# A change to a kernel

A Trainium2 kernel in Tile. Each change is traced through the code before it is run; then its result is given, and at the end why.

## The inputs

From the reference program:

~~~python
D_MODEL = 1024
BATCH = 1
SEQ = 256
DEPTH = 1
CHUNK = 64
N_META = 16
D_MIX = D_MODEL
A_WIDTH = D_MIX // 2
A_HEAD_DIM = 64
A_HEADS = A_WIDTH // (2 * A_HEAD_DIM)
B_WIDTH = D_MIX - A_WIDTH
B_KEY_DIM = 128
B_VAL_DIM = 128
B_HEADS = B_WIDTH // B_VAL_DIM
ROPE_THETA = 10000.0
Q_BLOCK = 128
A_QK = A_HEADS * 2 * A_HEAD_DIM
A_V = A_HEADS * 2 * A_HEAD_DIM
B_QF = B_HEADS * B_KEY_DIM
B_IG = B_HEADS * B_VAL_DIM
IN_SPLITS = (A_QK, A_QK, A_V, B_QF, B_QF, B_IG, B_IG)
D_IN = A_QK * 2 + A_V + B_QF * 2 + B_IG * 2
N_EXPERTS = 32
TOP_K = 4
D_EXPERT = D_MODEL
SWIGLU_ALPHA = 1.702
SWIGLU_LIMIT = 7.0
EXPERT_BLOCK = 256
DEEPNORM_ALPHA = (2 * DEPTH) ** 0.25
DEEPNORM_BETA = (8 * DEPTH) ** -0.25
LN_EPS = 1e-5
RMS_EPS = 1e-5
kernel_name = 'hybrid_diffattn_hgrn2_moe_block'
_drawn_inputs = setup_inputs
def setup_inputs(seed: int = 0) -> dict:
    key = jax.random.key(seed)
    ks = jax.random.split(key, 24)
    f32 = jnp.float32
    nrm = lambda k, s: jax.random.normal(k, s, f32)
    return {
        'x': nrm(ks[0], (BATCH, SEQ, D_MODEL)),
        'meta_tokens': nrm(ks[1], (N_META, D_MODEL)),
        'ln_emb_g': 1.0 + 0.02 * nrm(ks[2], (D_MODEL,)),
        'ln_emb_b': 0.02 * nrm(ks[3], (D_MODEL,)),
        'w_in': nrm(ks[4], (DEPTH, D_MODEL, D_IN)) * D_MODEL ** -0.5,
        'lambda_q1': 0.1 * nrm(ks[5], (DEPTH, A_HEAD_DIM)),
        'lambda_k1': 0.1 * nrm(ks[6], (DEPTH, A_HEAD_DIM)),
        'lambda_q2': 0.1 * nrm(ks[7], (DEPTH, A_HEAD_DIM)),
        'lambda_k2': 0.1 * nrm(ks[8], (DEPTH, A_HEAD_DIM)),
        'subln_g': 1.0 + 0.02 * nrm(ks[9], (DEPTH, 2 * A_HEAD_DIM)),
        'hgrn_lb_table': 0.5 * nrm(ks[10], (DEPTH + 1, B_QF)),
        'hgrn_norm_g': 1.0 + 0.02 * nrm(ks[11], (DEPTH, B_VAL_DIM)),
        'w_out': nrm(ks[12], (DEPTH, D_MIX, D_MODEL)) * (D_MIX ** -0.5) * DEEPNORM_BETA,
        'ln1_g': 1.0 + 0.02 * nrm(ks[13], (DEPTH, D_MODEL)),
        'ln1_b': 0.02 * nrm(ks[14], (DEPTH, D_MODEL)),
        'w_router': nrm(ks[15], (DEPTH, D_MODEL, N_EXPERTS)) * D_MODEL ** -0.5,
        'b_router': 0.01 * nrm(ks[16], (DEPTH, N_EXPERTS)),
        'w_gate_up': nrm(ks[17], (DEPTH, N_EXPERTS, D_MODEL, 2 * D_EXPERT)) * D_MODEL ** -0.5,
        'b_gate_up': 0.01 * nrm(ks[18], (DEPTH, N_EXPERTS, 2 * D_EXPERT)),
        'w_down': nrm(ks[19], (DEPTH, N_EXPERTS, D_EXPERT, D_MODEL)) * (D_EXPERT ** -0.5) * DEEPNORM_BETA,
        'b_down': 0.01 * nrm(ks[20], (DEPTH, N_EXPERTS, D_MODEL)),
        'ln2_g': 1.0 + 0.02 * nrm(ks[21], (DEPTH, D_MODEL)),
        'ln2_b': 0.02 * nrm(ks[22], (DEPTH, D_MODEL)),
    }
def setup_inputs(seed=0):
    import zlib
    import numpy as np
    out = dict(_drawn_inputs(seed))
    spreads = {}
    factors = {'lambda_q1': 8.0,
     'subln_g': 3.368,
     'hgrn_lb_table': 2.848,
     'hgrn_norm_g': 4.573,
     'b_router': 3.047,
     'b_gate_up': 8.0,
     'b_down': 8.0,
     'ln2_g': 2.745,
     'ln2_b': 2.828}
    for name, (base, spread) in spreads.items():
        noise = np.random.default_rng([zlib.crc32(name.encode()), seed]).standard_normal(out[name].shape)
        drawn = base * np.exp(spread * noise) if base else spread * noise
        out[name] = jnp.asarray(drawn.astype(out[name].dtype))
    for name, factor in factors.items():
        out[name] = (out[name] * factor).astype(out[name].dtype)
    return out
~~~

## The kernel

This version passes the check below. Parts that the changes do not touch are left out, as marked.

~~~python
import math
from contextlib import ExitStack
import numpy as np
import concourse.bacc as bacc
import concourse.bass as bass
import concourse.tile as tile
from concourse import mybir
from concourse.bass_utils import run_bass_kernel_spmd
F32 = mybir.dt.float32
F32R = mybir.dt.float32r
I32 = mybir.dt.int32
U32 = mybir.dt.uint32
AF = mybir.ActivationFunctionType
OP = mybir.AluOpType
PSUM = mybir.MemoryType.PSUM if hasattr(mybir, "MemoryType") else bass.MemoryType.PSUM
P = 128
D = 1024
T = 256
NM = 16
L = T + NM
NE = 32
SL = 64
KT = D // P
# ... lines 24 to 38 stand in the diff
NC_VEC, NC_VEC0 = 46, 16
STEPS = """
project 0
project 1, split 3, prefetch 1, split 4
project 2, fold 0, split 5
project 3
project 4, fold 1, split 6, split 7
# ... lines 46 to 63 left out
project 23, scores 0 1, split 24, split 25, turn 0 0, scores 1 0
project 24, rope_k 3, scores 1 1, turn 0 1, split 26, split 27
project 25, turn 1 0, scores 2 0, rope_q 3
project 26, turn 1 1, begin 0, scores 2 1, values_a 0, split 28
project 27, values_a 2, out_a 0, scores 3 0, begin 1, turn 2 0, values_a 1, mix 0 0, split 29, out_a 1, scores 3 1
turn 3 0, split 30, turn 2 1, mix 0 1, norm 0, values_a 3, out_a 2, mix 0 2, norm 1, turn 3 1, mix 1 0, split 31
mix 1 1, prefetch 3, norm 2, mix 1 2, out_a 3, mix 1 3, norm 3, split 32, mix 0 3, split 33, split 34, mix 1 4
# ... lines 71 to 78 stand in the diff
    c[:, C_ID:C_ID + P] = np.eye(P)
# ... lines 80 to 92 stand in the diff
    x = np.zeros((P, NC_MIX), np.float32)
    rot = np.zeros((P, P), np.float32)
    for m in range(2):
        for j in range(32):
# ... lines 97 to 103 stand in the diff
    ang = np.concatenate([ang, ang, ang, ang], axis=1).T
    x[:, E_COS:E_COS + L] = np.cos(ang)
    x[:, E_SIN:E_SIN + L] = np.sin(ang)
    for lv, m in enumerate((1, 2, 4, 8, 16)):
        tt = np.arange(P).reshape(-1, 2, m)[:, 1].reshape(-1)
        x[:, E_MSK + lv * 64:E_MSK + lv * 64 + 64] = (
            (i[:, None] // (2 * m) == tt[None, :] // (2 * m)) & ((i[:, None] // m) % 2 == 0))
    return c, x
def build(ctx, tc, x, meta, consts_d, mixc_d, vecs_d, rows_d, win_d, wout_d, wr_d, br_d, bgu_d, bdn_d, wexp_d, out):
    nc = tc.nc
    cpool = ctx.enter_context(tc.tile_pool(name="cpool", bufs=1))
    small = ctx.enter_context(tc.tile_pool(name="small", bufs=2))
    ps = ctx.enter_context(tc.tile_pool(name="ps", bufs=2, space=bass.MemoryType.PSUM))
# ... lines 117 to 122 left out
    ring = ctx.enter_context(tc.tile_pool(name="ring", bufs=RING))
# ... lines 124 to 128 left out
    def t1(name, shape=(P, L), dt=F32):
        return cpool.tile(list(shape), dt, name=name, tag="t1", bufs=T1)
    def t4(name, shape=(P, D), dt=F32):
        return cpool.tile(list(shape), dt, name=name, tag="t4", bufs=T4)
    h = cpool.tile([P, 2, D], F32, name="h")
    con = cpool.tile([P, NC_CONST], F32, name="con")
    vec = cpool.tile([P, NC_VEC], F32, name="vec")
    mixc = pool.tile([P, NC_MIX], F32, name="mixc")
# ... lines 137 to 139 left out
    def fetch(i):
        t = pool.tile([P, 1024], F32, name="wraw", tag="raw", bufs=RAW)
# ... lines 142 to 144 left out
    def split(i):
        raw = wraw.pop(i)
        hi = wpool.tile([P, 1024], F32R, name="whi", tag="hi", bufs=SPL)
        lo = wpool.tile([P, 1024], F32R, name="wlo", tag="lo", bufs=SPL)
        nc.scalar.copy(hi, raw)
        eng = nc.gpsimd if i < 3 or i % 2 else nc.vector
        eng.tensor_tensor(lo, raw, hi.bitcast(F32), op=OP.subtract)
        parts[i] = (hi, lo)
        if i + RAW < 36:
            fetch(i + RAW)
    epst = cpool.tile([P, 1], F32, name="epst")
    nc.vector.memset(epst, EPS)
    warm = small.tile([P, 1], F32, name="warm", bufs=1)
    nc.scalar.activation(warm, epst, AF.Sqrt)
# ... lines 159 to 161 left out
            nc.sync.dma_start(h[:, a, c * 512:(c + 1) * 512], xv[:, a, c * 512:(c + 1) * 512])
    nc.scalar.dma_start(con[:, 0:P], consts_d[:, 0:P])
    nc.scalar.dma_start(vec[:, 0:NC_VEC0], vecs_d[:, 0:NC_VEC0])
    ident = con[:, C_ID:C_ID + P]
    ones = con[:, C_ONE:C_ONE + P]
    for i in range(RAW):
        fetch(i)
# ... lines 169 to 175 stand in the diff
    nc.sync.dma_start(br, br_d)
    def row_bcast(r, name):
        t = t4(name)
        nc.sync.dma_start(t, bass.AP(tensor=rows_d.tensor, offset=rows_d.offset + r * D, ap=[[0, P], [1, D]]))
        return t
    def ln_stats(src, n, nm):
        st = small.tile([P, 2, 6], F32, name="st_" + nm, tag="st", bufs=3)
        for c in range(2):
            nc.vector.bn_stats(st[:n, c, :], src[:, c * 512:(c + 1) * 512])
        mv = small.tile([P, 2], F32, name="mv_" + nm, tag="mv", bufs=3)
        nc.vector.bn_aggr(mv[:n], st[:n])
        sd = small.tile([P, 1], F32, name="sd_" + nm, tag="sd", bufs=3)
        nc.scalar.activation(sd[:n], mv[:n, 1:2], AF.Sqrt, bias=epst[:n], scale=1.0)
        rs = small.tile([P, 1], F32, name="rs_" + nm, tag="rs", bufs=3)
        nc.vector.reciprocal(rs[:n], sd[:n])
# ... lines 191 to 197 left out
    for src, n, c0 in ((hm[:, :], NM, 0), (h[:, 0, :], P, NM), (h[:, 1, :], P, NM + P)):
        mu, rs = ln_stats(src, n, "e")
        nc.vector.tensor_scalar(src, src, mu, rs, op0=OP.subtract, op1=OP.mult)
        for k in range(KT):
            nc.tensor.transpose(tb[k][:, c0:c0 + n], src[:, k * P:(k + 1) * P], ident[:n, :n])
    for k in range(KT):
        h32 = t1("h32")
        nc.scalar.activation(h32, tb[k][:, 0:L], AF.Identity, bias=vec[:, V_EB + k:V_EB + k + 1],
                             scale=vec[:, V_EG + k:V_EG + k + 1])
        nc.vector.tensor_copy(hH[:, k, :], h32)
        nc.vector.tensor_tensor(hL[k], h32, hH[:, k, :].bitcast(F32), op=OP.subtract)
    lb = cpool.tile([P, 4], F32, name="lb")
    olb = cpool.tile([P, 4], F32, name="olb")
    nlam = cpool.tile([P, 1], F32, name="nlam")
    sub8 = cpool.tile([P, 1], F32, name="sub8")
    def bounds():
        nc.sync.dma_start(vec[:, NC_VEC0:], vecs_d[:, NC_VEC0:])
        lbd = small.tile([P, 4], F32, name="lbd", bufs=1)
        nc.vector.tensor_tensor(lbd, vec[:, V_LB:V_LB + 4], vec[:, V_LB + 4:V_LB + 8], op=OP.subtract)
        nc.scalar.activation(lb, lbd, AF.Sigmoid)
        nc.vector.tensor_scalar(olb, lb, -1.0, 1.0, op0=OP.mult, op1=OP.add)
        nc.vector.tensor_scalar(sub8, vec[:, V_SUB:V_SUB + 1], 1.0 - LAM0, None, op0=OP.mult)
    def lam():
        lp = small.tile([64, 2], F32, name="lp", bufs=1)
        nc.vector.tensor_tensor(lp, vec[0:64, V_LAM:V_LAM + 2], vec[0:64, V_LAM + 2:V_LAM + 4], op=OP.mult)
        b = bank("g")
        nc.tensor.matmul(b[:, 0:2], ones[0:64, :], lp, start=True, stop=True)
        le = small.tile([P, 2], F32, name="le", bufs=1)
        nc.scalar.activation(le, b[:, 0:2], AF.Exp)
        nc.vector.scalar_tensor_tensor(nlam, le[:, 1:2], -LAM0, le[:, 0:1], op0=OP.add, op1=OP.subtract)
    def router_fold(half):
# ... lines 229 to 238 stand in the diff
        nc.tensor.matmul(b[:, 0:NE], ones[0:1, :], br, start=True, stop=True)
        for k in range(KT):
            nc.tensor.matmul(b[:, NE:2 * NE], ones, wr[:, k, :], start=(k == 0), stop=(k == KT - 1))
        nc.vector.tensor_copy(brb, b[:, 0:NE])
        nc.vector.scalar_tensor_tensor(wr, b[:, None, NE:2 * NE].to_broadcast([P, KT, NE]), -1.0 / D, wr, op0=OP.mult,
                                       op1=OP.add)
    def residual():
        eg, eb = row_bcast(0, "eg"), row_bcast(1, "eb")
        rows["g1"], rows["b1"] = row_bcast(2, "g1"), row_bcast(3, "b1")
        for a in range(2):
            nc.gpsimd.tensor_tensor(h[:, a, :], h[:, a, :], eg, op=OP.mult)
            nc.gpsimd.tensor_tensor(h[:, a, :], h[:, a, :], eb, op=OP.add)
    rc, rings = [0], []
    def chunk(src, parts=1):
        i = rc[0]
        rc[0] += 1
        j = i if i < RING + 4 else (i - RING - 4) % (RING + 3)
        if i == RING + 1:
            t = cpool.tile([P, 4096], F32, name="wchunk", tag="yacc")
        elif j < RING:
            t = ring.tile([P, 4096], F32, name="wchunk", tag="w")
        else:
            t = rings[0 if j == RING else 1].tile([P, 4096], F32, name="wchunk", tag="w")
        for j in range(parts):
            js = slice(j * 4096 // parts, (j + 1) * 4096 // parts)
            nc.sync.dma_start(t[:, js], src[:, js])
        return t
    def project(i, n, post):
        whi, wlo = parts.pop(i)
        b = bank("pj")
        for k in range(KT):
            ks = slice(k * P, (k + 1) * P)
            for j, (w, v) in enumerate(((whi, hH[:, k]), (whi, hL[k]), (wlo, hH[:, k]))):
# ... lines 272 to 300 left out
    yHL = cpool.tile([P, 2, 8, T], F32R, name="yHL", tag="yacc")
    yH, yL = yHL[:, 0], yHL[:, 1]
    def post_f(m):
        def post(b):
            s, s2 = t1("sgf"), t1("sgn")
# ... lines 306 to 338 left out
    def hg_level(lv):
# ... lines 340 to 356 left out
        if m <= 64:
# ... lines 358 to 360 left out
            st["T"] = Tn
        bv = b.rearrange("p (i t) -> p i t", t=64)
        if m <= 16:
            msk = mixc[:, E_MSK + lv * 64:E_MSK + (lv + 1) * 64].bitcast(I32)
            dst = ATv.rearrange("p i (n u m) -> p i n u m", u=2, m=m)[:, :, :, 1, :]
            nc.vector.copy_predicated(
                dst, msk.rearrange("p (n m) -> p n m", m=m)[:, None, :, :].to_broadcast([P, 8, 64 // m, m]),
                bv.rearrange("p i (n m) -> p i n m", m=m))
        elif m <= 64:
            for q in range(64 // m):
                nc.scalar.copy(ATv[q * 2 * m:q * 2 * m + m, :, q * 2 * m + m:(q + 1) * 2 * m],
                               bv[q * 2 * m:q * 2 * m + m, :, q * m:(q + 1) * m])
        else:
            nc.scalar.copy(ATx.rearrange("p h t -> p (h t)"), b)
        if m <= 8:
# ... lines 376 to 378 left out
            nc.gpsimd.tensor_tensor(Kmv[:, :, 0, :], Kmv[:, :, 0, :], Tmv[:, :, 1:2].to_broadcast([P, nbm, m]), op=OP.mult)
# ... lines 380 to 382 left out
    def hg_meta():
        for c in range(2):
            b = bank("s")
            for j in range(2):
                nc.tensor.matmul(b[0:NM, j * T:(j + 1) * T], Km[:, 2 * c + j, :], Qx[:, 2 * c + j, :],
                                 start=True, stop=True)
            nc.scalar.copy(ATm[:, 2 * c:2 * c + 2, :].rearrange("p h t -> p (h t)"), b[0:NM])
    def post_v(nm, m):
        def post(b):
            s = take(vts, "vt")
            nc.scalar.copy(s, b)
            vals[nm, m] = s
        return post
    def v_turn(nm, m):
        vx, vm = vals[nm]
        s = vals.pop((nm, m))
        c = bank("g")
        nc.tensor.transpose(c[0:NM, 0:P], s[:, 0:NM], ident)
        for a in range(2):
            nc.tensor.transpose(c[:, P + a * P:2 * P + a * P], s[:, NM + a * P:NM + (a + 1) * P], ident)
# ... lines 403 to 405 left out
    def post_r(key, n):
        def post(b):
            s = take(rss, "rs")
            nc.scalar.copy(s[:, 0:n], b)
            rp[key] = s
        return post
    def rope(key, dst, m, n):
        s = rp.pop(key)
        c = bank("g")
        nc.tensor.matmul(c[:, 0:n], mixc[:, E_ROT:E_ROT + P], s[:, 0:n], start=True, stop=True)
        t = t1("rt")
        nc.vector.tensor_tensor(t[:, 0:n], c[:, 0:n], mixc[:, E_SIN + L - n:E_SIN + L], op=OP.mult)
        nc.gpsimd.tensor_tensor(s[:, 0:n], s[:, 0:n], mixc[:, E_COS + L - n:E_COS + L], op=OP.mult)
        nc.vector.tensor_tensor(dst[:, m, :], s[:, 0:n], t[:, 0:n], op=OP.add)
    os = {}
    def square(row, o):
        sq = t1("sq")
        nc.scalar.activation(sq[:, 0:T], o, AF.Square)
        os[row] = (o, sq)
# ... lines 425 to 433 stand in the diff
            nc.vector.tensor_tensor(sd, sd, sg[:, row - 4, :], op=OP.mult)
            gcol = vec[:, V_HN:V_HN + 1]
        y = t1("y32")[:, 0:T]
        nc.vector.scalar_tensor_tensor(y, o, gcol, sd, op0=OP.mult, op1=OP.mult)
        nc.scalar.copy(yH[:, row, :], y)
        nc.vector.tensor_tensor(yL[:, row, :], y, yH[:, row, :].bitcast(F32), op=OP.subtract)
    aT = {}
    def scores(hh, a):
        nk = NM + P * (a + 1)
        sc = [bank("s")[:, 0:nk] for m in range(2)]
        for m in range(2):
            nc.tensor.matmul(sc[m], qT[m * 64:(m + 1) * 64, hh, a * P:(a + 1) * P],
                             kT[m * 64:(m + 1) * 64, hh, 0:nk], start=True, stop=True)
        mx = small.tile([P, 2], F32, name="mx", bufs=3)
        for m in range(2):
            nc.vector.memset(sc[m][0:64, nk - 64:nk], -1e30)
            nc.vector.tensor_reduce(mx[:, m:m + 1], sc[m], axis=mybir.AxisListType.X, op=OP.max)
        nc.vector.tensor_scalar(mx, mx, -0.125, None, op0=OP.mult)
        p = take(prs, "pr")
        z = small.tile([P, 2], F32, name="z", bufs=3)
        for m in range(2):
            nc.scalar.activation(p[:, m, 0:nk], sc[m], AF.Exp, bias=mx[:, m:m + 1], scale=0.125,
# ... lines 456 to 459 left out
        nc.vector.scalar_tensor_tensor(p[:, 0, 0:nk], p[:, 0, 0:nk], z[:, 0:1], p[:, 1, 0:nk],
                                       op0=OP.mult, op1=OP.add)
        aT[hh, a] = p
    def a_turn(hh, a):
        p = aT.pop((hh, a))
# ... lines 465 to 468 left out
        nc.tensor.transpose(c[0:NM, 0:P], p[:, 0, 0:NM], ident)
        for s in range(a + 1):
            nc.tensor.transpose(c[:, (s + 1) * P:(s + 2) * P], p[:, 0, NM + s * P:NM + (s + 1) * P], ident)
        nc.scalar.copy(aTm[:, a * P:(a + 1) * P], c[0:NM, 0:P])
        nc.scalar.copy(aT0[:, a * P:(2 * a + 1) * P], c[:, P:(a + 2) * P])
    def out_a(hh):
        aTm, aT0 = aT.pop(hh)
        va, vam = vals["a"]
        o = bank("s")[:, 0:T]
        hs = slice(hh * P, (hh + 1) * P)
        nc.tensor.matmul(o, vam[:, hs], aTm, start=True, stop=False)
        nc.tensor.matmul(o, va[:, 0, hs], aT0[:, 0:T], start=False, stop=False)
        nc.tensor.matmul(o[:, P:T], va[:, 1, hs], aT0[:, T:T + P], start=False, stop=True)
        square(hh, o)
    def out_b(hh):
        vb, vbm = vals["b"]
        o = bank("s")[:, 0:T]
# ... lines 486 to 488 left out
        nc.tensor.matmul(o[:, P:T], vb[:, 0, hs], ATx[:, hh, :], start=False, stop=False)
        nc.tensor.matmul(o[:, P:T], vb[:, 1, hs], ATd[:, hh, 1, :], start=False, stop=True)
        square(4 + hh, o)
    posts = []
    for m in range(4):
        posts += [(L, post_f(m)), (T, post_q(m))]
    posts += [(L, post_v("b", m)) for m in range(4)]
    posts += [(T, post_g(m)) for m in range(4)]
    for m in range(4):
        posts += [(T, post_r(("q", m), T)), (L, post_r(("k", m), L))]
# ... lines 499 to 529 left out
    msk = cpool.tile([P, 2, NE], F32, name="msk")
    gat = cpool.tile([P, 2, NE], F32, name="gat")
    psm = cpool.tile([P, 2, NE], F32, name="psm")
    hTs, mus = {}, {}
    def total1(a):
        ha = h[:, a, :]
        for c in range(2):
            cs = slice(c * 512, (c + 1) * 512)
            nc.vector.scalar_tensor_tensor(ha[:, cs], ha[:, cs], ALPHA, mix[a][c], op0=OP.mult, op1=OP.add)
        mus[a] = ln_stats(ha, P, "l1")
    def turn1(a):
        hTs[a] = t4("h1T", (P, KT, P))
        for c in range(2):
            b = bank("s")
            for k in range(4):
                nc.tensor.transpose(b[:, k * P:(k + 1) * P], h[:, a, (c * 4 + k) * P:(c * 4 + k + 1) * P], ident)
            nc.scalar.copy(hTs[a][:, c * 4:c * 4 + 4, :], b.rearrange("p (k t) -> p k t", t=P))
    lg = bank("g").rearrange("p (a q e) -> p a q e", a=2, q=8)
    def logits(a):
        for k in range(KT):
            nc.tensor.matmul(lg[:, a, 0:4, :], hTs[a][:, k, :], wr[:, k, None, :].to_broadcast([P, 4, NE]),
                             start=(k == 0), stop=(k == KT - 1))
    ls = small.tile([P, 2, NE], F32, name="lgs", bufs=1)
    m8 = small.tile([P, 2, 8], F32, name="m8", bufs=1)
    def choose(a):
        nc.vector.scalar_tensor_tensor(ls[:, a, :], lg[:, a, 0, :], mus[a][1], brb, op0=OP.mult, op1=OP.add)
        i8 = small.tile([P, 8], U32, name="i8")
        nc.vector.max(m8[:, a, :], ls[:, a, :])
        nc.vector.max_index(i8, m8[:, a, :], ls[:, a, :])
        f8 = small.tile([P, 8], F32, name="f8")
        nc.vector.tensor_copy(f8, i8)
        eq = small.tile([P, 4, NE], F32, name="eq", bufs=1)
        nc.vector.tensor_tensor(eq, con[:, None, C_IOTA:C_IOTA + NE].to_broadcast([P, 4, NE]),
                                f8[:, 0:4][:, :, None].to_broadcast([P, 4, NE]), op=OP.is_equal)
        nc.vector.tensor_reduce(msk[:, a, :], eq.rearrange("p j e -> p e j"), axis=mybir.AxisListType.X, op=OP.add)
    cn = bank("g")[:, 0:2 * NE].rearrange("p (a e) -> p a e", a=2)
    def position(a):
        nc.tensor.matmul(cn[:, a, :], con[:, C_TRI:C_TRI + P], msk[:, a, :], start=True, stop=(a == 0))
        if a:
            nc.tensor.matmul(cn[:, a, :], ones, msk[:, 0, :], start=False, stop=True)
        nc.vector.scalar_tensor_tensor(psm[:, a, :], cn[:, a, :], 1.0, msk[:, a, :], op0=OP.add, op1=OP.mult)
    g1, b1 = rows["g1"], rows["b1"]
    def affine(a):
        mu, rs = mus[a]
        ha = h[:, a, :]
        nmr = small.tile([P, 1], F32, name="nmr")
        nc.vector.scalar_tensor_tensor(nmr, mu, -1.0, rs, op0=OP.mult, op1=OP.mult)
        c0 = 512 if a else 0
        if a:
            nc.vector.scalar_tensor_tensor(ha[:, 0:c0], ha[:, 0:c0], mu, g1[:, 0:c0], op0=OP.subtract, op1=OP.mult)
            nc.vector.scalar_tensor_tensor(ha[:, 0:c0], ha[:, 0:c0], rs, b1[:, 0:c0], op0=OP.mult, op1=OP.add)
        nc.scalar.activation(ha[:, c0:], ha[:, c0:], AF.Identity, bias=nmr, scale=rs)
        nc.gpsimd.tensor_tensor(ha[:, c0:], ha[:, c0:], g1[:, c0:], op=OP.mult)
        nc.gpsimd.tensor_tensor(ha[:, c0:], ha[:, c0:], b1[:, c0:], op=OP.add)
    def weigh(a):
        nm = small.tile([P, 1], F32, name="nm")
        nc.vector.tensor_scalar(nm, m8[:, a, 0:1], -1.0, None, op0=OP.mult)
        ex = small.tile([P, NE], F32, name="ex")
        nc.scalar.activation(ex, ls[:, a, :], AF.Exp, bias=nm, scale=1.0)
        e4 = small.tile([P, 4], F32, name="e4")
        zz = small.tile([P, 1], F32, name="zz")
# ... lines 591 to 600 stand in the diff
        w = P // n
        nc.vector.tensor_tensor(G[:, a], con[:, None, C_IOTA1:C_IOTA1 + w].to_broadcast([P, n, w]),
                                pc[:, a, :][:, :, None].to_broadcast([P, n, w]), op=OP.is_equal)
    def gather(G, amid=None):
        XT = t4("XT", (P, KT, P))
        bs = [bank("s") for _ in range(2)]
        for a in range(2):
            if a and amid:
                amid()
            for k in range(KT):
                nc.tensor.matmul(bs[k // 4][:, k % 4 * P:(k % 4 + 1) * P], h[:, a, k * P:(k + 1) * P],
                                 G[:, a].rearrange("p n w -> p (n w)"), start=(a == 0 and k % 4 == 0),
                                 stop=(a == 1 and k % 4 == 3))
        for c in range(2):
            (nc.vector.tensor_copy if c else nc.scalar.copy)(XT[:, c * 4:(c + 1) * 4, :],
                                                             bs[c].rearrange("p (k s) -> p k s", s=P))
        return XT
    def gated(G, gc, n):
        Gg = t1("Gg", (P, 2, n, P // n))
        nc.vector.tensor_tensor(Gg, G, gc[:, :, :, None].to_broadcast([P, 2, n, P // n]), op=OP.mult)
        return Gg
    def turned(Gg):
        cb = bank("g")
        for a in range(2):
            nc.tensor.transpose(cb[:, a * P:(a + 1) * P], Gg[:, a].rearrange("p n w -> p (n w)"), ident)
        C = t1("C", (P, 2, P))
        nc.vector.tensor_copy(C, cb[:, 0:T].rearrange("p (a t) -> p a t", a=2))
        return C
    def swiglu(gu):
        g = t1("g", (P, 256))
        up = t1("up", (P, 256))
        sgm = t1("sgm", (P, 256))
        nc.vector.tensor_scalar(g, gu[:, 0:256], 7.0, None, op0=OP.min)
        nc.scalar.activation(sgm, g, AF.Sigmoid, scale=1.702)
        nc.vector.tensor_scalar(up, gu[:, 256:512], 7.0, -7.0, op0=OP.min, op1=OP.max)
        nc.vector.scalar_tensor_tensor(up, up, 1.0, g, op0=OP.add, op1=OP.mult)
        nc.vector.tensor_tensor(up, up, sgm, op=OP.mult)
        return up
    def act_turn(up):
        tr = bank("g")
        for c in range(2):
            nc.tensor.transpose(tr[:, c * P:(c + 1) * P], up[:, c * P:(c + 1) * P], ident)
# ... lines 643 to 648 stand in the diff
                if p == q:
# ... lines 650 to 658 stand in the diff
                    for ab in range(2):
                        nc.tensor.matmul(gu[ab * 64:(ab + 1) * 64, :], X[:, kh * 4 + k, u * SL:(u + 1) * SL],
                                         wv[:, k, ab * 512:(ab + 1) * 512], start=False, stop=(kh == 1 and k == 3))
                if half and kh == 0:
                    half()
                then(pp * 2 + kh)
            return swiglu(gu)
        def down(c):
            wv = w(4 + c).rearrange("p (f c) -> p f c", f=KT)
            for f in range(KT):
                if len(aTs) == f // 4:
                    aTs.append(act_turn(ups[1]))
                for ab in range(2):
                    nc.tensor.matmul(dn[c][ab * 64:(ab + 1) * 64, 0:256],
                                     aTs[f // 4][:, f % 2, f // 2 % 2 * 64:f // 2 % 2 * 64 + 64],
                                     wv[:, f, ab * 256:(ab + 1) * 256], start=(f == 0), stop=(f == KT - 1))
                if c == 1 and f == 1:
                    then(6)
            for ab in range(2):
                nc.scalar.copy(
                    Y[u * 64:(u + 1) * 64, c * 512 + ab * 256:c * 512 + (ab + 1) * 256],
                    dn[c][ab * 64:(ab + 1) * 64, 0:256])
# ... lines 681 to 683 left out
        then(4)
# ... lines 685 to 688 left out
        then(5)
        down(1)
    def expert128(X, Y, w, sel, amid=()):
        def then(p):
            for q, f in amid:
                if p == q:
                    f()
# ... lines 696 to 702 stand in the diff
                    for k in range(4):
                        nc.tensor.matmul(gus[ab], X[:, kh * 4 + k, :], wv[:, k, ab * 512:(ab + 1) * 512],
                                         start=False, stop=(kh == 1 and k == 3))
                then(pp * 2 + kh)
            return [swiglu(g) for g in gus]
        def down(c):
            wv = w(4 + c).rearrange("p (f c) -> p f c", f=KT)
            for f in range(KT):
                nc.tensor.matmul(dn[c], aT[f // 2][:, f % 2, :], wv[:, f, :], start=(f == 0), stop=(f == KT - 1))
            (nc.vector.tensor_copy if c else nc.scalar.copy)(Y[:, c * 512:(c + 1) * 512], dn[c])
        ups = gate_up(0)
        ups += gate_up(1)
        aT = [act_turn(v) for v in ups[0:2]]
        then(4)
        aT += [act_turn(v) for v in ups[2:4]]
        dn = [bank("pj") for _ in range(2)]
        down(0)
        then(5)
        down(1)
    def expert32(X, Y, u, w, sel, amid=()):
        def then(p):
            for q, f in amid:
                if p == q:
# ... lines 726 to 733 stand in the diff
                for q in range(4):
                    nc.tensor.matmul(gu[q * 32:(q + 1) * 32, :], X[:, kh * 4 + k, us],
                                     wv[q // 2][:, k, q % 2 * 512:(q % 2 + 1) * 512], start=False,
                                     stop=(kh == 1 and k == 3))
            then(kh)
        up = swiglu(gu)
        then(4)
        at = act_turn(up)
        dn = bank("pj")
        wv = [w(4 + c).rearrange("p (f c) -> p f c", f=KT) for c in range(2)]
        for f in range(KT):
            for q in range(4):
                nc.tensor.matmul(dn[q * 32:(q + 1) * 32, 0:256], at[:, f % 2, f // 2 * 32:(f // 2 + 1) * 32],
                                 wv[q // 2][:, f, q % 2 * 256:(q % 2 + 1) * 256], start=(f == 0), stop=(f == KT - 1))
            if f == 3:
                then(5)
        for q in range(4):
            nc.scalar.copy(Y[us, q * 256:(q + 1) * 256], dn[q * 32:(q + 1) * 32, 0:256])
    def spread(q):
        row = late["both"][:, 2 + q, :]
        for c in range(2):
            b = bank("s")
            nc.tensor.matmul(b, ones[0:1, :], row[0:1, c * 512:(c + 1) * 512], start=True, stop=True)
            nc.scalar.copy(row[:, c * 512:(c + 1) * 512], b)
    def combine(C, Y):
        acc = late["both"]
        for a in range(2):
            for c in range(2):
                cs = slice(c * 512, (c + 1) * 512)
                o = bank("s")
                nc.tensor.matmul(o, C[:, a, :], Y[:, cs], start=True, stop=True)
                nc.vector.tensor_tensor(acc[:, a, cs], acc[:, a, cs], o, op=OP.add)
    def dynamic(e6, parts=1):
        return lambda i: chunk(wexp_d[bass.ds(e6 + i, 1)].rearrange("a p c -> p (a c)"), parts if i > 2 else 1)
    def weights(r, parts=1):
        if r < NS:
            return lambda i: pre[r * 6 + i] if r * 6 + i < len(pre) else chunk(wexp_d[r * 6 + i])
        return dynamic(nc.sync.value_load(ordi[0:1, r:r + 1], min_val=0, max_val=(NE - 1) * 6), parts)
# ... lines 772 to 781 stand in the diff
            for q in range(4):
                nc.tensor.matmul(b[q * NE:(q + 1) * NE, 0:1], msk[:, a, :], ones[:, 0:1], start=(a == 0), stop=(a == 1))
        for a in range(2):
            nc.tensor.matmul(b[:, NE:2 * NE], ones, msk[:, a, :], start=(a == 0), stop=(a == 1))
        nc.vector.tensor_copy(cc, b[:, 0:1])
        kc = small.tile([P, 1], F32, name="kc", bufs=1)
        nc.vector.scalar_tensor_tensor(kc, cc, float(NE), con[:, C_KC:C_KC + 1], op0=OP.mult, op1=OP.add)
        kr = small.tile([P, NE], F32, name="kr", bufs=1)
        nc.vector.scalar_tensor_tensor(kr, b[:, NE:2 * NE], float(NE), con[:, C_KR:C_KR + NE], op0=OP.mult, op1=OP.add)
        rk = small.tile([P, 1], F32, name="rk", bufs=1)
        nc.vector.tensor_scalar(kr, kr, kc, 0.0, op0=OP.is_gt, op1=OP.add, accum_out=rk)
        nc.vector.tensor_scalar(perm, con[:, C_IOTA:C_IOTA + NE], rk, None, op0=OP.is_equal)
    def places():
        b = bank("g")
        nc.tensor.matmul(b[0:1, 0:NE], con[0:NE, C_KC + 1:C_KC + 2], perm[0:NE, :], start=True, stop=True)
        nc.tensor.matmul(b[0:1, NE:2 * NE], cc[0:NE, :], perm[0:NE, :], start=True, stop=True)
        ordf = small.tile([1, 65], F32, name="ordf", bufs=1)
        nc.vector.tensor_copy(ordf[:, 0:NE], b[0:1, 0:NE])
        nc.vector.tensor_tensor(ordf[:, NE:2 * NE], b[0:1, NE:2 * NE], con[0:1, C_CAP:C_CAP + NE], op=OP.is_gt)
# ... lines 801 to 803 left out
    def gates_turn():
        late["bdn"] = t4("bdn", (NE, D))
        nc.scalar.dma_start(late["bdn"], bdn_d)
        late["gT"] = gT = t1("gT", (NE, T))
        for a in range(2):
            gt = bank("g")
            nc.tensor.transpose(gt[0:NE, 0:P], gat[:, a, :], ident)
            nc.scalar.copy(gT[:, a * P:(a + 1) * P], gt[0:NE, 0:P])
    def places_turn():
        late["pT"] = pT = t1("pT", (NE, 2, P))
        for a in range(2):
            b = bank("g")
            nc.tensor.transpose(b[0:NE, 0:P], psm[:, a, :], ident)
# ... lines 817 to 832 stand in the diff
            nc.scalar.dma_start(late["both"][0:1, 2 + q, :], rows_d[4 + q:5 + q, :])
        acc, bdn, gT = late["both"], late.pop("bdn"), late.pop("gT")
        for a in range(2):
            for c in range(2):
                cs = slice(c * 512, (c + 1) * 512)
                b = bank("s")
                nc.tensor.matmul(b, gT[:, a * P:(a + 1) * P], bdn[:, cs], start=True, stop=True)
                nc.vector.scalar_tensor_tensor(acc[:, a, cs], h[:, a, cs], ALPHA, b, op0=OP.mult, op1=OP.add)
# ... lines 841 to 852 left out
    G = t1("G", (P, 2, 2, SL))
    hot1(G, psm[:, :, 0:2], 2, 0)
    XT = gather(G, lambda: (position(1), hot1(G, psm[:, :, 0:2], 2, 1)))
    ranks()
    total, Cs, Ys, Gs = {}, {}, {}, {}
    coming = {0: XT}
    def one_hots(i):
        us = slice(UNITS[i][0], UNITS[i][0] + len(UNITS[i]))
        Gs[i] = hot(psms[:, :, us], len(UNITS[i]))
        coming[i] = gather(Gs[i])
    def slot_gates(i):
        us = slice(UNITS[i][0], UNITS[i][0] + len(UNITS[i]))
        Cs[i] = turned(gated(Gs[i], gats[:, :, us], len(UNITS[i])))
    def weigh_first():
        for a in range(2):
            weigh(a)
        Gs[0] = gated(G, gat[:, :, 0:2], 2)
    def turn_first():
        gates_turn()
        Cs[0] = turned(Gs[0])
    def begin_total():
        for a in range(2):
            total[a] = [bank("s") for _ in range(2)]
            for c in range(2):
                nc.tensor.matmul(total[a][c], ident, late["both"][:, a, c * 512:(c + 1) * 512], start=True, stop=False)
# ... lines 878 to 883 stand in the diff
        Ys[i] = t4("Y")
        for u, r in enumerate(unit):
            amid = []
            if u == 0 and i:
                amid.append((4, lambda: combine(Cs.pop(i - 1), Ys.pop(i - 1))))
            if u == 0 and i == end:
                amid.append((5, begin_total))
            if u and i == end:
                amid.append((6, lambda: end_total(0)))
            if i in (end - 2, end - 1) and u == len(unit) - 1:
                amid.append((3, lambda: spread(i - end + 2)))
            if i == 0:
                amid += ([(0, places), (0, weigh_first), (1, turn_first), (2, places_turn), (3, sort)] if u == 0 else
# ... lines 897 to 906 stand in the diff
                expert64(XT, Ys[i], u, weights(r, 4 if i == end and u else 1), sel, amid)
            else:
                expert128(XT, Ys[i], weights(r), sel, amid)
    end_total(1)
    ov = out.rearrange("(a p) d -> p a d", p=P)
    acc = late["both"]
    def finish(src):
        g2, b2 = acc[:, 2, :], acc[:, 3, :]
        st = small.tile([P, 2, 2, 6], F32, name="st_l2", bufs=1)
        mv = small.tile([P, 2, 2], F32, name="mv_l2", bufs=1)
        rs = small.tile([P, 2], F32, name="rs_l2", bufs=1)
        nmr = small.tile([P, 2], F32, name="nmr_l2", bufs=1)
        for c in range(2):
            for a in range(2):
                nc.vector.bn_stats(st[:, a, c, :], src(a, c))
                if c:
                    nc.vector.bn_aggr(mv[:, a, :], st[:, a])
                    nc.scalar.activation(rs[:, a:a + 1], mv[:, a, 1:2], AF.Sqrt, bias=epst, scale=1.0)
        res = [t4("res") for _ in range(2)]
# ... lines 926 to 928 left out
        for a in range(2):
            nc.scalar.activation(res[a][:, 0:512], src(a, 0), AF.Identity, bias=nmr[:, a:a + 1], scale=rs[:, a:a + 1])
        for a in range(2):
            f0, f1 = res[a][:, 0:512], res[a][:, 512:1024]
            nc.vector.scalar_tensor_tensor(f1, src(a, 1), mv[:, a, 0:1], g2[:, 512:1024], op0=OP.subtract, op1=OP.mult)
            nc.vector.scalar_tensor_tensor(f1, f1, rs[:, a:a + 1], b2[:, 512:1024], op0=OP.mult, op1=OP.add)
            eng = nc.vector if a else nc.gpsimd
            eng.tensor_tensor(f0, f0, g2[:, 0:512], op=OP.mult)
            eng.tensor_tensor(f0, f0, b2[:, 0:512], op=OP.add)
# ... lines 938 to 940 left out
    for a in range(2):
        for c in range(2):
            nc.scalar.copy(acc[:, a, c * 512:(c + 1) * 512], total[a][c])
    order.close()
    anyv = nc.values_load(ordi[0:1, 64:65], min_val=0, max_val=1)
    with tc.If(anyv > 0):
        with tc.For_i(0, NE, 1) as r:
            ovr = nc.values_load(ordi[0:1, bass.ds(r + NE, 1)], min_val=0, max_val=1)
# ... lines 949 to 965 stand in the diff
    f = lambda a: np.ascontiguousarray(np.asarray(a))
    x = f(i["x"]).reshape(T, D)
    vec = np.zeros((P, NC_VEC), np.float32)
    vec[:, V_EG:V_EG + 8] = f(i["ln_emb_g"]).reshape(8, P).T
    vec[:, V_EB:V_EB + 8] = f(i["ln_emb_b"]).reshape(8, P).T
    vec[:, V_SUB] = f(i["subln_g"])[0]
    vec[:, V_HN] = f(i["hgrn_norm_g"])[0]
    vec[:, V_LB:V_LB + 8] = f(i["hgrn_lb_table"]).reshape(8, P).T
    vec[:, V_G1:V_G1 + 8] = f(i["ln1_g"])[0].reshape(8, P).T
    vec[:, V_B1:V_B1 + 8] = f(i["ln1_b"])[0].reshape(8, P).T
    vec[0:64, V_LAM:V_LAM + 4] = np.stack([f(i[k])[0] for k in ("lambda_q1", "lambda_q2", "lambda_k1", "lambda_k2")], 1)
    rows = np.stack([f(i["ln_emb_g"]), f(i["ln_emb_b"]), f(i["ln1_g"])[0], f(i["ln1_b"])[0], f(i["ln2_g"])[0],
                     f(i["ln2_b"])[0]])
    win = f(i["w_in"])[0].reshape(8, P, 28, P).transpose(2, 1, 0, 3).reshape(28, P, 1024)[PIECES]
# ... lines 980 to 986 stand in the diff
                    .transpose(0, 4, 1, 3, 2, 5, 7, 6).reshape(NE, 4, P, 4096))
    wexp[:, 4:6] = f(i["w_down"])[0].reshape(NE, 8, P, 2, 512).transpose(0, 3, 2, 1, 4).reshape(NE, 2, P, 4096)
    cc, xc = constants()
    return dict(x=x, meta=f(i["meta_tokens"]), consts=cc, mixc=xc, vecs=vec, rows=rows, win=win, wout=wout, wr=wr,
                br=br, bgu=bgu, bdn=bdn, wexp=wexp.reshape(NE * 6, P, 4096))
def kernel(**inputs):
    nc = bacc.Bacc("TRN2", target_bir_lowering=False, num_devices=1)
    arrays, args = {}, []
    for name, a in layouts(inputs).items():
        a = np.ascontiguousarray(a)
        arrays["in_" + name] = a
        args.append(nc.dram_tensor("in_" + name, a.shape, mybir.dt.from_np(a.dtype), kind="ExternalInput").ap())
    out = nc.dram_tensor("out_0", (T, D), F32, kind="ExternalOutput").ap()
# ... lines 1000 to 1002 left out
    return r.results[0]["out_0"].reshape(1, T, D)
~~~

## The check

Each version is built for the chip and then run in the instruction-level simulator with its race detector on. The run must end, and the outputs must be finite and agree with the reference within bounds. A version can fail by a data race, a semaphore race, a deadlock, NaN or inf, wrong values, a read of memory that it has not written, or a refusal by the build. The simulator fills memory that was never written with NaN and refuses most reads of bytes that still belong to an earlier tile. Tile gives a tile its slot at its first write; tiles of one tag take their slots in the order in which the code first writes them, while other ready work may be reordered; a deadlock over slots is found when the kernel is built.

## Change 1, to the kernel above

~~~diff
--- before.py
+++ after.py
@@ -24,15 +24,16 @@
 ALPHA = 2.0 ** 0.25
 LAM0 = 0.8 - 0.6 * math.exp(0.0)
 EPS = 1e-5
-RING, RAW, SPL, T1, T4 = 6, 4, 3, 10, 4
+RING, RAW, SPL, T1, T4 = 6, 4, 3, 9, 4
 PIECES = ([j for m in range(4) for j in (16 + m, 12 + m)] + [20, 21, 22, 23, 24, 25, 26, 27]
           + [j for m in range(4) for j in (m, 4 + m)] + [8, 9, 10, 11])
 HEADS = [4, 5, 6, 7, 0, 1, 2, 3]
 C_ID, C_TRI, C_ONE, C_IOTA, C_IOTA1 = 0, 128, 256, 384, 416
-C_KC = C_IOTA1 + 256
-C_KR, C_GRP, C_CAP = C_KC + 2, C_KC + 2 + NE, C_KC + 6 + NE
+C_KC = C_IOTA1 + P
+C_KR, C_GRP, C_SEL = C_KC + 2, C_KC + 2 + NE, C_KC + 4 + NE
+C_CAP = C_SEL + 2 * 2
 NC_CONST = C_CAP + NE
-E_ROT, E_AVG, E_COS = 0, 128, 256
+E_ROT, E_COS = 0, 128
 E_SIN, E_MSK = E_COS + L, E_COS + 2 * L
 NC_MIX = E_MSK + 5 * 64
 V_EG, V_EB, V_SUB, V_HN, V_LB, V_LAM, V_G1, V_B1 = 0, 8, 16, 17, 18, 26, 30, 38
@@ -71,8 +72,8 @@
 mix 0 4, split 35, close, prefetch 1, mix 0 5, mix 1 5, mix 0 6, mix 0 7, mix 1 6
 """
 NS = 2
-UNITS = [(0, 1), (28, 29, 30, 31), (2,), (18, 19), (16, 17), (24, 25, 26, 27), (3,), (14, 15), (4,), (20, 21, 22, 23),
-         (5,), (12, 13), (10, 11), (8, 9), (6, 7)]
+UNITS = [(0, 1), (28, 29, 30, 31), (2,), (18, 19), (16, 17), (3,), (14, 15), (24, 25, 26, 27), (4,), (12, 13), (10, 11),
+         (5,), (8, 9), (20, 21, 22, 23), (6, 7)]
 def constants():
     c = np.zeros((P, NC_CONST), np.float32)
     i = np.arange(P)
@@ -80,13 +81,16 @@
     c[:, C_TRI:C_TRI + P] = i[:, None] < i[None, :]
     c[:, C_ONE:C_ONE + P] = 1.0
     c[:, C_IOTA:C_IOTA + NE] = np.arange(NE)
-    c[:, C_IOTA1:C_IOTA1 + 256] = np.arange(1, 257)
+    c[:, C_IOTA1:C_IOTA1 + P] = np.arange(1, P + 1)
     e = np.arange(NE)
     key = np.where(e < NS, 1e6 - e, NE - 1 - e)
     c[:, C_KC] = key[i % NE]
     c[:, C_KC + 1] = 6 * (i % NE)
     c[:, C_KR:C_KR + NE] = key
-    c[:, C_GRP:C_GRP + 4] = i[:, None] // NE == np.arange(4)
+    for j in range(2):
+        c[:, C_GRP + j] = i // NE % 2 == j
+        for r in range(NS):
+            c[:, C_SEL + j * NS + r] = (i // NE % 2 == j) & (i % NE == r)
     for unit in UNITS:
         for r in unit:
             c[:, C_CAP + r] = P // len(unit)
@@ -97,7 +101,6 @@
             rot[m * 64 + j, m * 64 + 32 + j] = -1.0
             rot[m * 64 + 32 + j, m * 64 + j] = 1.0
     x[:, E_ROT:E_ROT + P] = rot.T
-    x[:, E_AVG:E_AVG + P] = 1.0 / P
     pos = np.arange(L, dtype=np.float32)
     inv = (1.0 / (np.float32(10000.0) ** (np.arange(0, 64, 2, dtype=np.float32) / np.float32(64)))).astype(np.float32)
     ang = (pos[:, None] * inv[None, :]).astype(np.float32)
@@ -169,7 +172,7 @@
     wr = cpool.tile([P, KT, NE], F32, name="wr")
     br = cpool.tile([1, NE], F32, name="br")
     brb = cpool.tile([P, NE], F32, name="brb")
-    bgu = cpool.tile([P, 512], F32, name="bgu")
+    bgu = cpool.tile([P, 2, 512], F32R, name="bgu")
     rows = {}
     nc.sync.dma_start(con[:, P:], consts_d[:, P:])
     nc.sync.dma_start(wr, wr_d)
@@ -229,10 +232,13 @@
         b = bank("g")
         if half == 0:
             nc.sync.dma_start(mixc, mixc_d)
-            nc.sync.dma_start(bgu, bgu_d)
             for k in range(KT):
                 nc.tensor.matmul(b[0:1, 0:NE], vec[:, V_B1 + k:V_B1 + k + 1], wr[:, k, :], start=(k == 0),
                                  stop=(k == KT - 1))
+            braw = t4("braw", (P, 2, 512))
+            nc.sync.dma_start(braw, bgu_d)
+            nc.scalar.copy(bgu, braw)
+            nc.gpsimd.tensor_tensor(bgu[64:P], braw[64:P], bgu[64:P].bitcast(F32), op=OP.subtract)
             nc.vector.tensor_tensor(br, b[0:1, 0:NE], br, op=OP.add)
             nc.vector.tensor_tensor(wr, wr, vec[:, V_G1:V_G1 + 8][:, :, None].to_broadcast([P, KT, NE]), op=OP.mult)
             return
@@ -425,9 +431,9 @@
     def fin(row):
         o, sq = os.pop(row)
         c = bank("g")
-        nc.tensor.matmul(c[:, 0:T], mixc[:, E_AVG:E_AVG + P], sq[:, 0:T], start=True, stop=True)
+        nc.tensor.matmul(c[:, 0:T], ones, sq[:, 0:T], start=True, stop=True)
         sd = t1("sdr")[:, 0:T]
-        nc.scalar.activation(sd, c[:, 0:T], AF.Sqrt, bias=epst, scale=1.0)
+        nc.scalar.activation(sd, c[:, 0:T], AF.Sqrt, bias=epst, scale=1.0 / P)
         nc.vector.reciprocal(sd, sd)
         gcol = sub8
         if row >= 4:
@@ -591,10 +597,10 @@
         nc.scalar.activation(e4, m8[:, a, 0:4], AF.Exp, bias=nm, scale=1.0, accum_out=zz)
         nc.vector.reciprocal(zz, zz)
         nc.vector.scalar_tensor_tensor(gat[:, a, :], ex, zz, msk[:, a, :], op0=OP.mult, op1=OP.mult)
-    def hot(pc, n, base=0):
+    def hot(pc, n):
         w = P // n
         G = t1("G", (P, 2, n, w))
-        nc.vector.tensor_tensor(G, con[:, None, None, C_IOTA1 + base:C_IOTA1 + base + w].to_broadcast([P, 2, n, w]),
+        nc.vector.tensor_tensor(G, con[:, None, None, C_IOTA1:C_IOTA1 + w].to_broadcast([P, 2, n, w]),
                                 pc[:, :, :, None].to_broadcast([P, 2, n, w]), op=OP.is_equal)
         return G
     def hot1(G, pc, n, a):
@@ -643,6 +649,12 @@
         at = t1("at", (P, 2, P))
         nc.vector.tensor_copy(at, tr[:, 0:256].rearrange("p (c s) -> p c s", c=2))
         return at
+    def bias_of(src, n):
+        t = t1("sel", (P, 256), F32R)
+        k = 6 if n == 4 else 2
+        src = src[:, 2:4] if k == 2 and src.shape[1] == 6 else src
+        nc.gpsimd.tensor_copy(t[:, 0:k * P // n].rearrange("p (j w) -> p j w", j=k), src.to_broadcast([P, k, P // n]))
+        return t[:, 0:k * P // n]
     def expert64(X, Y, u, w, sel, amid=()):
         def then(p):
             for q, f in amid:
@@ -650,9 +662,7 @@
                     f()
         def gate_up(pp, half=None):
             gu = bank("pj")
-            for ab in range(2):
-                nc.tensor.matmul(gu[ab * 64:(ab + 1) * 64, :], sel(pp * 2 + ab).to_broadcast([P, SL]), bgu,
-                                 start=True, stop=False)
+            nc.tensor.matmul(gu, sel, bgu[:, pp], start=True, stop=False)
             for kh in range(2):
                 wv = w(pp * 2 + kh).rearrange("p (k c) -> p k c", k=4)
                 for k in range(4):
@@ -696,7 +706,7 @@
         def gate_up(pp):
             gus = [bank("s" if pp else "pj") for _ in range(2)]
             for ab in range(2):
-                nc.tensor.matmul(gus[ab], sel(pp * 2 + ab).to_broadcast([P, P]), bgu, start=True, stop=False)
+                nc.tensor.matmul(gus[ab], sel[:, ab * P:(ab + 1) * P], bgu[:, pp], start=True, stop=False)
             for kh in range(2):
                 wv = w(pp * 2 + kh).rearrange("p (k c) -> p k c", k=4)
                 for ab in range(2):
@@ -726,8 +736,8 @@
                     f()
         us = slice(u * 32, (u + 1) * 32)
         gu = bank("pj")
-        for q in range(4):
-            nc.tensor.matmul(gu[q * 32:(q + 1) * 32, :], sel(q).to_broadcast([P, 32]), bgu, start=True, stop=False)
+        for pp in range(2):
+            nc.tensor.matmul(gu, sel[:, 64 - 64 * pp:192 - 64 * pp], bgu[:, pp], start=(pp == 0), stop=False)
         for kh in range(2):
             wv = [w(pp * 2 + kh).rearrange("p (k c) -> p k c", k=4) for pp in range(2)]
             for k in range(4):
@@ -772,10 +782,9 @@
     perm = small.tile([P, NE], F32, name="perm", bufs=1)
     cc = small.tile([P, 1], F32, name="cc", bufs=1)
     ordi = cpool.tile([1, 65], I32, name="ordi")
-    sels = cpool.tile([P, 4, NE], F32, name="sels")
+    sels = cpool.tile([P, 6, NE], F32, name="sels")
     psms = cpool.tile([P, 2, NE], F32, name="psms")
     gats = cpool.tile([P, 2, NE], F32, name="gats")
-    gatx = cpool.tile([P, 2, NE], F32, name="gatx")
     def ranks():
         b = bank("g")
         for a in range(2):
@@ -817,16 +826,15 @@
             nc.scalar.copy(pT[:, a, :], b[0:NE, 0:P])
     def sort():
         pT, gT = late.pop("pT"), late["gT"]
-        for q in range(4):
-            nc.vector.tensor_scalar(sels[:, q, :], perm, con[:, C_GRP + q:C_GRP + q + 1], None, op0=OP.mult)
+        for q in range(6):
+            nc.vector.tensor_scalar(sels[:, q, :], perm, con[:, C_GRP + q - 2:C_GRP + q - 1] if 2 <= q < 4 else 0.0, None,
+                                    op0=OP.mult)
         for a in range(2):
             b = bank("g")
             nc.tensor.matmul(b[:, 0:NE], pT[:, a, :], perm[0:NE, :], start=True, stop=True)
             nc.tensor.matmul(b[:, NE:2 * NE], gT[:, a * P:(a + 1) * P], perm[0:NE, :], start=True, stop=True)
             nc.vector.tensor_copy(psms[:, a, :], b[:, 0:NE])
             nc.vector.tensor_copy(gats[:, a, :], b[:, NE:2 * NE])
-        nc.vector.tensor_tensor(gatx, psms, con[:, None, C_CAP:C_CAP + NE].to_broadcast([P, 2, NE]), op=OP.is_gt)
-        nc.vector.tensor_tensor(gatx, gatx, gats, op=OP.mult)
     def begin_acc():
         late["both"] = cpool.tile([P, 4, D], F32, name="acc", tag="yacc")
         for q in range(2):
@@ -878,6 +886,12 @@
     def end_total(c):
         for a in range(2):
             nc.tensor.matmul(total[a][c], Cs[end][:, a, :], Ys[end][:, c * 512:(c + 1) * 512], start=False, stop=True)
+    chosen = {}
+    def choose_bias(i, r):
+        src = con[:, C_SEL:C_SEL + 2 * NS].rearrange("p (j r) -> p j r", j=2) if r < NS else sels
+        chosen[r] = bias_of(src[:, :, r:r + 1], len(UNITS[i]))
+    line = [(i, r) for i, unit in enumerate(UNITS) for r in unit]
+    choose_bias(*line.pop(0))
     end = len(UNITS) - 1
     for i, unit in enumerate(UNITS):
         XT = coming.pop(i)
@@ -897,10 +911,10 @@
                          [(2, begin_acc)])
             if u == len(unit) - 1 and i < end:
                 amid += [(4, lambda: one_hots(i + 1)), (5, lambda: slot_gates(i + 1))]
-            if i == 0:
-                sel = lambda q: ident[:, q * NE + r:q * NE + r + 1]
-            else:
-                sel = lambda q: sels[:, q, r:r + 1]
+            sel = chosen.pop(r)
+            if line:
+                j, q = line.pop(0)
+                choose_bias(j, q)
             if len(unit) == 4:
                 expert32(XT, Ys[i], u, weights(r), sel, amid)
             elif len(unit) == 2:
@@ -949,17 +963,20 @@
             with tc.If(ovr > 0):
                 pc = small.tile([P, 2, 1], F32, name="pc", bufs=1)
                 gc = small.tile([P, 2, 1], F32, name="gc", bufs=1)
-                sc = small.tile([P, 4, 1], F32, name="sc", bufs=1)
+                sc = small.tile([P, 6, 1], F32, name="sc", bufs=1)
                 nc.vector.tensor_copy(pc, psms[:, :, bass.ds(r, 1)])
-                nc.vector.tensor_copy(gc, gatx[:, :, bass.ds(r, 1)])
+                nc.vector.tensor_tensor(gc, pc, con[:, None, bass.ds(r + C_CAP, 1)].to_broadcast([P, 2, 1]), op=OP.is_gt)
+                nc.vector.tensor_tensor(gc, gc, gats[:, :, bass.ds(r, 1)], op=OP.mult)
                 nc.vector.tensor_copy(sc, sels[:, :, bass.ds(r, 1)])
                 e6 = nc.sync.value_load(ordi[0:1, bass.ds(r, 1)], min_val=0, max_val=(NE - 1) * 6)
                 for base in (0, P):
-                    G = hot(pc, 1, base)
+                    if base:
+                        nc.vector.tensor_scalar(pc, pc, float(-base), None, op0=OP.add)
+                    G = hot(pc, 1)
                     XT = gather(G)
                     C = turned(gated(G, gc, 1))
                     Y = t4("Y")
-                    expert128(XT, Y, dynamic(e6), lambda q: sc[:, q, :])
+                    expert128(XT, Y, dynamic(e6), bias_of(sc, 1))
                     combine(C, Y)
         finish(lambda a, c: acc[:, a, c * 512:(c + 1) * 512])
 def layouts(i):
@@ -980,7 +997,7 @@
     wout = f(i["w_out"])[0].reshape(8, P, 1024)[HEADS]
     wr = f(i["w_router"])[0].reshape(8, P, NE).transpose(1, 0, 2)
     br = f(i["b_router"])[0].reshape(1, NE)
-    bgu = f(i["b_gate_up"])[0].reshape(NE, 4, 256, 2).transpose(1, 0, 3, 2).reshape(P, 512)
+    bgu = np.tile(f(i["b_gate_up"])[0].reshape(NE, 2, 2, 256, 2).transpose(2, 0, 1, 4, 3).reshape(64, 2, 512), (2, 1, 1))
     bdn = f(i["b_down"])[0]
     wexp = np.empty((NE, 6, P, 4096), np.float32)
     wexp[:, 0:4] = (f(i["w_gate_up"])[0].reshape(NE, 2, 4, P, 2, 2, 256, 2)
~~~

### Trace

1. The hunks in order.
 - Constants: `T1` goes from 10 to 9, `C_IOTA1` shrinks to 128 columns, `C_GRP` to 2, `C_SEL` is added, `E_AVG` goes.
 - `UNITS` is reordered.
 - `constants()`: `C_GRP` and `C_SEL` are filled by `i // NE % 2`, and the average matrix is dropped.
 - `bgu` becomes `[P, 2, 512]` F32R.
 - `router_fold`: a new `braw` (tag t4) is loaded, copied and subtracted.
 - `fin`: `ones` with `scale=1.0 / P`.
 - `hot` loses `base`.
 - `bias_of` is new (tag t1, written by GpSimd).
 - `expert64`, `expert128` and `expert32` take a tile `sel`.
 - `sels` has 6 rows and `gatx` is gone.
 - `sort`, `choose_bias` and `line` change to match.
 - The overflow loop shifts `pc` and builds `gc` locally.
 - `layouts`: `bgu` is rearranged.

2. Constants. `C_GRP` spans 2 columns and `C_SEL = C_KC + 4 + NE` follows it. `C_CAP = C_SEL + 4` leaves 2*NS = 4 columns for `C_SEL`. No overlap, and `consts_d` is built with the same names. `hot` uses w up to 128, which equals the new iota width. Closed.

3. `fin`: the matmul with ones gives the sum, and the Sqrt activation computes sqrt(sum/128 + eps), as the average matrix did. `ones` arrives by `nc.sync.dma_start(con[:, P:], ...)`. Closed.

4. Bias layout. `reshape(NE, 2, 2, 256, 2).transpose(2, 0, 1, 4, 3).reshape(64, 2, 512)` puts (ab, e) on 64 partitions and pp on the middle dimension; the tile repeats it on partitions 64-127. The ScalarE copy rounds all 128 partitions to F32R. `nc.gpsimd.tensor_tensor(bgu[64:P], braw[64:P], bgu[64:P].bitcast(F32), ...)` then leaves the remainder on the upper half, in SBUF only. A selector of ones at partitions ab*32+e and 64+ab*32+e therefore sums high and low parts. `C_GRP` with `i // NE % 2 == j` gives exactly that against `perm`, whose partitions repeat every 32. Closed.

5. `braw` in t4 with 4 slots: it is released after the subtract, which depends on nothing beyond its DMA and the ScalarE copy. Later t4 tiles can follow it. Closed on the printed lines.

6. Selector shapes.
 - Four-expert unit: k = 6, w = 32, 192 columns; `sels` rows 0, 1, 4, 5 are perm*0, rows 2, 3 the groups. pp=0 takes columns 64:192, so output rows 0-31 and 32-63 get ab 0 and 1 and the rest zero. pp=1 takes 0:128, so rows 64-95 and 96-127 get theirs, accumulated with `start=(pp == 0)`. This agrees with q = 2*pp + ab.
 - Pair: 128 columns. Single: 256 columns, sliced `ab * P`.
 - `src[:, 2:4]` handles the 6-row source; the r < 2 source has 2 rows.
 Closed.

7. Does `choose_bias` read `sels` before `sort`? The initial call uses r=0 and the i=0, u=0 trip picks r=1, both from `con`. The u=1 trip picks r=28, after expert64 of u=0 has run `(3, sort)`. Closed.

8. T1 = 9: can slots cycle? In a single unit, after `gate_up(1)` the live t1 tiles are `Cs[i-1]`, `Cs[i]`, the next selector and up0, up1, up2, with g, up3, sgm on top: nine, the current selector having been released after its last bias matmul. At `slot_gates`: `Cs[i]`, next selector, G, four `at`, Gg: eight, and the new C is written only after G has been released. It is tight but fits. Closed.

9. Overflow loop: `gc` is computed from `pc` before `pc` has 128 subtracted on the second base; unselected zeros become -128 and match no iota value. The cap comes from `con` at `r + C_CAP`. `sc` has 6 rows and `bias_of(sc, 1)` takes 2:4. Closed.

10. `UNITS` order. `C_CAP` is filled from `UNITS` and `line` follows the loop, so ranks agree. What else depends on position? `if i in (end - 2, end - 1) and u == len(unit) - 1: amid.append((3, lambda: spread(i - end + 2)))`. By count there are 15 units, so end = 14. Before, indices 12 and 13 were (10, 11)... counted again: index 12 was (10, 11), 13 was (8, 9), 14 (6, 7), all pairs for `expert64`, which calls `then(pp * 2 + kh)`, reaching 3. Now index 11 is (5,), 12 is (8, 9), 13 is (20, 21, 22, 23), 14 is (6, 7).

11. Does index 13 reach point 3? Its length is 4, so it goes to `expert32`. The calls there are `then(kh)` for kh in 0, 1, then `then(4)`, then `then(5)` at f == 3. No call has p = 3. `then` runs f only when `p == q`, so the entry `(3, spread(1))` at u = 3 is never run. Index 12 runs `spread(0)` at point 3 of its second expert. The line that appends is outside every hunk and unchanged.

12. What is left unwritten? `begin_acc` gives `late["both"]` (tag yacc, `[P, 4, D]`) its rows: `nc.scalar.dma_start(late["both"][0:1, 2 + q, :], ...)` writes partition 0 only of rows 2 and 3. `spread(q)` is what broadcasts `row[0:1]` by a ones matmul and copies it to all 128 partitions. With `spread(1)` absent, `acc[1:128, 3, :]` has no writer. `finish` sets `b2 = acc[:, 3, :]` and reads `b2[:, 512:1024]` and `b2[:, 0:512]` on every partition. The yacc slot earlier held `yHL` and a `wchunk`, so those bytes were last written by earlier tiles.

13. Could another line fill it? The left-out lines 926-928 stand inside `finish` between the `res` tiles and the first activation, and 938-940 after the last add; every printed call of `spread` is the one append. `combine` and `begin_acc` touch rows 0 and 1 only. Nothing printed closes this.

14. Other position-dependent entries: i == end is still a pair, so `(5, begin_total)` and `(6, ...)` are reached. `expert32` units reach 4 and 5 for `combine`, `one_hots` and `slot_gates`.

15. Weighing: the selector rework, the bias split and the nine slots hold together. The reorder loses `spread(1)` on every schedule, so the final addition of the second norm's bias reads 127 partitions that this tile never received. The forecast is a refused read of bytes belonging to an earlier tile, met in `finish`. Had such a read been let through, the result would be wrong values instead.

Verdict before the run: it reads memory that it has not written, or goes out of bounds (chance of passing: 4 in 100).

### Result

The version read memory that it had not written, or went out of bounds.

~~~text
RuntimeError: Attempt to read data for sbuf tensor acc_2276 (id: 306) accessed memory that's potentially conflicting with
  - wchunk_1896 (line 263, 
~~~

## Trying a fix

Steps 10 to 12 found it. In the message, `acc_2276` is the `acc` tile of tag `yacc`, and `wchunk_1896`, from line 263, is the chunk that held the slot earlier; the list is cut after it. Every expert form must reach the point at which `spread` is queued.

~~~diff
--- before.py
+++ after.py
@@ -906,5 +906,5 @@
                 amid.append((6, lambda: end_total(0)))
             if i in (end - 2, end - 1) and u == len(unit) - 1:
-                amid.append((3, lambda: spread(i - end + 2)))
+                amid.append((1, lambda: spread(i - end + 2)))
             if i == 0:
                 amid += ([(0, places), (0, weigh_first), (1, turn_first), (2, places_turn), (3, sort)] if u == 0 else
~~~

`expert32`, `expert64` and `expert128` all call `then(1)`, so `spread(0)` runs in unit 12 and `spread(1)` in unit 13, and rows 2 and 3 of `acc` reach all 128 partitions before `finish`. The new order takes `s` banks a little earlier, while only a `pj` bank is accumulating, and no t1 or t4 slot. What remains is a wrong value that the refused read hid, in the bias selectors or the overflow loop; both recount correctly. Chance of passing: 90 in 100.

The patched version passed the check.

The pass confirms that `spread(1)` was the missing writer; the patched version was not run on a chip. The patch cures the fault and keeps the new order, moving `spread(0)` from point 3 to point 1. The forecast's "while only a `pj` bank is accumulating" is false: `stop=(kh == 1 and k == 3)` has closed `gu` by `then(1)`. `(6, lambda: end_total(0))` would be lost alike if the last unit went to `expert32`.

## Why change 1 failed

The rule that decides the case is the checker's refusal of bytes that still belong to an earlier tile, stated in the check. Before the change index 13 was `(8, 9)`, a pair run by `expert64`, whose `then(pp * 2 + kh)` reaches 3; that protected the unchanged append. The message does not name the reading instruction, likely the `b2` operand. By the code, a chip would add old weights instead of the bias on 127 partitions, giving wrong output (not run).

The trace in hindsight. The forecast was right. Steps 10 to 12 decided it, and they hold. One clause of step 13 is false: `begin_acc` does not touch rows 0 and 1 only, since it also writes rows 2 and 3 on partition 0, as step 12 itself says; partitions 1 to 127 of row 3 still get nothing from it, so the conclusion stands. Step 13 also leaned on left-out lines inside `finish`; the pass of the patched version, which changes only the point of the append, bears it out. The same pass settles for the check the doubts on the selector layout, on `T1` at 9 and on `braw`. No second fault showed.

To carry over. When a list is reordered so that an element goes to a different routine, check that every callback attached by position has a point which that routine really calls, because a `then` that matches nothing drops its work silently.
